# A change to a kernel

A Trainium2 kernel in raw Bass. Each change is traced through the code before it is run; then its result is given, and at the end why.

## The inputs

From the reference program:

~~~python
D_MODEL = 1024
BATCH = 1
SEQ = 512
DEPTH = 1
MIX_DIM = D_MODEL
RWKV_HEADS = 8
RWKV_HEAD_DIM = 64
RWKV_DIM = RWKV_HEADS * RWKV_HEAD_DIM
LORA_W = 64
LORA_A = 64
LORA_G = 128
DIFF_HEADS = 4
DIFF_HEAD_DIM = 64
DIFF_DIM = DIFF_HEADS * 2 * DIFF_HEAD_DIM
RWKV_COLS = 3 * RWKV_DIM + LORA_W + LORA_A + LORA_G
DIFF_COLS = 3 * DIFF_DIM
IN_COLS = RWKV_COLS + DIFF_COLS
Q_BLOCK = 128
D_FF = 2816
CONV_WIDTH = 3
DECAY_SCALE = math.exp(-0.5)
RWKV_LN_EPS = 64e-5
NORM_EPS = 1e-6
SUBLN_EPS = 1e-5
NEG_INF = -1e30
D_CONV = D_MODEL // 2
D_POOL = D_MODEL // 2
D_SC = D_MODEL // 2
CONV_A_K = 31
SC_K = 3
POOL_WINDOWS = (2, 4, 8, 16)
N_POOL_GROUPS = len(POOL_WINDOWS)
POOL_GROUP_DIM = D_POOL // N_POOL_GROUPS
POOL_OUT_DIM = D_MODEL // N_POOL_GROUPS
MAX_WINDOW = max(POOL_WINDOWS)
N_BRANCH = 3
PROJ_SPLITS = (D_CONV, 2 * D_CONV, 2 * D_CONV + D_POOL, 2 * D_CONV + D_POOL + D_SC,
               2 * D_CONV + D_POOL + 2 * D_SC, 2 * D_CONV + D_POOL + 3 * D_SC)
def setup_inputs(seed=0):
    out = dict(first_inputs(seed))
    for name, value in second_inputs(seed + 1).items():
        if name != "x":
            out[name + "_2"] = value
    return out
def setup_inputs(seed=0):
    import zlib
    import numpy as np
    out = dict(_drawn_inputs(seed))
    spreads = {}
    factors = {'k_k': 6.963,
     'ln_x_b': 4.177,
     'lambda_q1': 5.401,
     'conv_b': 2.723,
     'norm_mix_g_2': 3.634,
     'conv_a_b_2': 21.926,
     'ln_a_g_2': 34.076,
     'ln_a_b_2': 30.727,
     'pool_scale_2': 7.391,
     'norm_x_g_2': 8.0,
     'norm_mem_g_2': 8.0,
     'norm_ffn_g_2': 4.288,
     'b_rg_2': 29.867,
     'b_re_2': 49.485,
     'norm_f_g_2': 7.901}
    for name, (base, spread) in spreads.items():
        noise = np.random.default_rng([zlib.crc32(name.encode()), seed]).standard_normal(out[name].shape)
        drawn = base * np.exp(spread * noise) if base else spread * noise
        out[name] = __import__('jax').numpy.asarray(drawn.astype(out[name].dtype))
    for name, factor in factors.items():
        out[name] = (out[name] * factor).astype(out[name].dtype)
    return out
~~~

## The kernel

This version passes the check below. Parts that the changes do not touch are left out, as marked.

~~~python
import math
from contextlib import ExitStack
import concourse.bass as bass
from concourse import mybir
F32 = mybir.dt.float32
F32R = mybir.dt.float32r
ALU = mybir.AluOpType
ACT = mybir.ActivationFunctionType
AX = mybir.AxisListType
P = 128
D = 1024
S = 512
# ... lines 13 to 54 left out
CCOLS = [("ident", P), ("ones", P), ("blk", P), ("eps", 8), ("alibi", S), ("mask_nr", 2 * HD), ("mask_lv", LEVELS * HD),
         ("reset", S), ("spare", S), ("id64", HD), ("invcnt", 4 * POOL_PAD), ("rank", 4),
         ("upto", P), ("count", P), ("token", 2 * TT), ("base", 16)]
# ... lines 58 to 73 left out
def build(nc, xT, memT, wstream, params, consts, lora, poolw, normf, out):
    with ExitStack() as ctx:
# ... lines 76 to 114 left out
        R = at("R", [4, S], ar)
# ... lines 116 to 126 left out
        ring = top_of["raw"] + 16 * KB
# ... lines 128 to 176 left out
        YB = at("YB", [2, 4, S], ar + 40 * KB)
# ... lines 178 to 181 left out
        most = at("most", [2], ar + 57 * KB + 384)
# ... lines 183 to 186 left out
        rows_out = at("rows_out", [16], ar + 58 * KB + 64, mybir.dt.uint32)
# ... lines 188 to 203 left out
        PL = at("PL", [4, S], ar + 48 * KB)
# ... lines 205 to 215 left out
        def cs(name, a=0, b=None):
            o, w = CO[name]
            return cst[:, o + a:o + (w if b is None else b)]
# ... lines 219 to 221 left out
        ident, ones, blk = cs("ident"), cs("ones"), cs("blk")
# ... lines 223 to 232 left out
        names = ("lam_dot lora_act at_sc at_mx at_e at_p at_t at_te at_o at_sq at_ss at_sd at_done rk_up rk_upg "
# ... lines 234 to 239 left out
                 "f_toke f_mask f_count f_flag f_g f_idx f_tx f_xh f_xl f_silu f_hid f_ht f_hh f_hl f_ye "
# ... lines 241 to 332 left out
        def _(pool):
# ... lines 334 to 342 left out
            def fetch(g):
                for e in range(4):
                    pool.wait_ge(s["f_idx"], 4 * g + e + 1)
# ... lines 346 to 349 left out
            def give(g):
                for h in range(2):
                    for e in range(4):
                        pool.wait_ge(s["f_ye"], 8 * g + 4 * h + e // 2 + 4)
                        at_row = bass.IndirectOffsetOnAxis(rows_out[:, 4 * g + e:4 * g + e + 1], 0)
                        nc.gpsimd.indirect_dma_start(YT[h], at_row, YB[:, h, e, :], None).then_inc(s[f"y_out{h}"], 16)
# ... lines 356 to 362 left out
        def _(pe):
# ... lines 364 to 790 left out
            def slot_rows(g):
                for e in range(4):
                    if e == 0 or g == 0:
                        pe.wait_ge(s["f_g"], 4 * g + (e + 1 if g == 0 else 4))
                    if g == 0 and e >= 2:
                        pe.wait_ge(s["f_idx"], e - 1)
# ... lines 797 to 814 left out
                for k in range(4):
                    last = nc.tensor.transpose(acc[:, 2 + q % 2, k * P:(k + 1) * P],
                                               XT[:, 4 * half + k, t * P:(t + 1) * P], ident)
                last.then_inc(s["f_tok"], 1)
            def gathered(i, first=False, last_group=False):
                n0, t0 = B0["moe"], T0["moe"]
                if first:
                    pe.wait_ge(s["f_xl"], 4)
                def turn_hidden(b):
                    pe.wait_ge(s["f_hid"], i * 8 + (b + 1))
                    if b >= 2:
                        pe.wait_ge(s["f_hl"], i * 8 + (b - 1))
                    else:
                        pe.wait_ge(s["f_ye"], i * 8 + 1)
                    nc.tensor.transpose(mb[:, 2 + b % 2, 0:P], tmp[:, b % 2, P:2 * P], ident).then_inc(s["f_ht"], 1)
                for b in range(8):
                    if b >= 2:
                        pe.wait_ge(s["f_hid"], i * 8 + (b - 1))
                    e, slot = b // 2, (n0 + b) % RING
                    for k in range(KT):
                        if k % 4 == 0:
                            pe.wait_ge(split_done, i * 24 + (parts_to(n0 + b - 1) + k // 4 + 1))
                        if b % 2 == 0 and k % 4 == 0:
                            pe.wait_ge(s["f_xl"], i * 8 + (2 * e + k // 4 + 1))
                        last = mm3(acc[:, b % 2, 0:2 * P],
                                   (XH[:, k, e * P:(e + 1) * P], XL[:, k, e * P:(e + 1) * P]),
                                   (wh[:, slot, k].rearrange("p a b -> p (a b)"),
                                    wl[:, slot, k].rearrange("p a b -> p (a b)")), k == 0, k == KT - 1)
                        if k % 4 == 3:
                            last.then_inc(acc_ready, 1)
                    if b:
                        turn_hidden(b - 1)
                    if first and b < 4:
                        turn_slots(b // 2, (2 + b) % 4)
                    elif b % 2 and not last_group:
                        turn_slots(i + 1, e)
                    if first and b in (5, 7):
                        slot_rows(2 + b // 7)
                    if b % 2 and last_group:
                        for q in (b - 1, b):
                            pe.wait_ge(s["f_toke"], 8 + max(0, q - 1))
                            turn_rows(q)
                turn_hidden(7)
                if first:
                    pe.wait_ge(s["f_idx"], 16)
                for b in range(4):
                    slot = (n0 + 8 + b) % RING
                    for e in range(4):
                        if e % 2 == 0:
                            pe.wait_ge(split_done, i * 24 + (parts_to(n0 + 7 + b) + e // 2 + 1))
                        if b >= 2 and e % 2 == 0:
                            pe.wait_ge(s["f_ye"], i * 8 + (2 * (b - 2) + e // 2 + 2))
                        for x in (2 * e, 2 * e + 1):
                            if b == 0:
                                pe.wait_ge(s["f_hl"], i * 8 + (x + 1))
                            last = mm3(mb[:, 2 * (b % 2) + e // 2, (e % 2) * 2 * P:(e % 2 + 1) * 2 * P],
                                       (GHH[:, x, :], GHL[:, x, :]),
                                       (wh[:, slot, x].rearrange("p a b -> p (a b)"),
                                        wl[:, slot, x].rearrange("p a b -> p (a b)")), x % 2 == 0, x % 2 == 1)
                        if e % 2:
                            last.then_inc(acc_ready, 1)
            for q in range(8):
                t, half = q // 2, q % 2
                pe.wait_ge(s["rx_g"], 4 * half + 4)
                if q >= 2:
                    pe.wait_ge(s["f_toke"], q - 1)
                for k in range(4):
                    last = nc.tensor.transpose(mb[:, 2 + q % 2, k * P:(k + 1) * P],
                                               XTG[:, 4 * half + k, t * P:(t + 1) * P], ident)
                last.then_inc(s["f_tok"], 1)
            pe.wait_ge(s["f_mask"], 1)
            for t in range(TT + 1):
                for j in range(min(t + 1, TT)):
                    last = mm(mb[:, 0, t * 16:(t + 1) * 16], (uptor if j == t else onesr)[:, :],
                              chosen[:, :, j, :], start=(j == 0), stop=(j == min(t, TT - 1)))
            last.then_inc(s["f_count"], 1)
            slot_rows(0)
            pe.wait_ge(s["f_flag"], 1)
            crowded = pe.value_load(flag[0:1, 0:1])
            slot_rows(1)
# ... lines 895 to 901 stand in the diff
                group("moe", 3, 8, spread=spread_gate)
                pe.wait_ge(x_ready, 32 + KT)
                for q in range(8):
                    if q >= 2:
                        pe.wait_ge(s["xf_ready"], q - 1)
                    turn_rows(q)
            with pe.Else():
                gathered(0, first=True)
                with pe.Fori(1, 3) as i:
                    gathered(i)
                gathered(3, last_group=True)
        @block.scalar
        def _(act):
            actv = nc.scalar.activation
            chain_n = [0]
            def link(ins):
                chain_n[0] += 1
                ins.then_inc(achain, 1)
                act.wait_ge(achain, chain_n[0])
            def split_hi_half(n, h, value, tiles):
                slot = n % RING
                if h:
                    act.wait_ge(loaded_2nd[slot], value - 16 * (-(-(MOE - slot) // RING)))
                else:
                    act.wait_ge(loaded[slot], value)
                act.wait_ge(acc_ready, tiles + (h - 1))
                actv(wh[:, slot, 4 * h:4 * h + 4].rearrange("p a b c -> p (a b c)"),
                     raw[:, slot, h * BLK // 2:(h + 1) * BLK // 2], ACT.Copy).then_inc(hi_done, 1)
            def split_hi(n, value, tiles=None):
                if n >= MOE:
                    for h in range(2):
                        split_hi_half(n, h, value, tiles)
                    return
                act.wait_ge(loaded[n % RING], value)
                if tiles is not None:
                    act.wait_ge(acc_ready, tiles)
                actv(wh[:, n % RING].rearrange("p a b c -> p (a b c)"), raw[:, n % RING, :], ACT.Copy).then_inc(hi_done, 1)
            def ahead(n, i=None, half=None):
                n += 3
                if n >= NBLK:
                    return
                value, tiles = 16 * (n // RING + 1), TILES_TO[n - RING] if n >= RING else None
                if i is not None:
                    value, tiles = i * (16 * 12 // RING) + value, i * 24 + tiles
                if half is None:
                    split_hi(n, value, tiles)
                else:
                    split_hi_half(n, half, value, tiles)
            def take(t, e, func, bank, ring, scale=1.0):
                act.wait_ge(acc_ready, t + 1)
                if not isinstance(e, int) or e >= 4:
                    act.wait_ge(ev_used, e - 3)
                actv(ev[:, ring, 2:S + 2], acc[:, bank, :], func, scale=scale).then_inc(evac, 1)
            def take_s(t, e, func=ACT.Copy):
                take(t, e, func, t % 4, e % 4)
            def direct(t, dst, src, scale=1.0):
                act.wait_ge(acc_ready, t + 1)
                actv(dst, src, ACT.Copy, scale=scale).then_inc(evac, 1)
            def square(q, src):
                if q >= 2:
                    act.wait_ge(sq_used, q - 1)
                actv(sq[:, q % 2, 0:src.shape[-1]], src, ACT.Square).then_inc(sq_ready, 1)
            def norm_root(r, nt=TT, preload=True):
                if preload:
                    actv(sml[:, 60:61], cs("eps", 0, 1), ACT.Sqrt)
                if r in WIDE:
                    if r in SUMMED:
                        act.wait_ge(sq_used, KT * (r + 1))
                    else:
                        act.wait_ge(st_sum, OTHERS[r])
                    actv(sqa[:, :], mb[:, 0, :], ACT.Sqrt, bias=cs("eps", 0, 1), scale=1.0 / D).then_inc(sd_ready, 1)
                    return
                else:
                    act.wait_ge(st_sum, OTHERS[r])
                    sums = mb[:, 0, 0:nt]
                actv(sd[:, 0:nt], sums, ACT.Sqrt, bias=cs("eps", 0, 1), scale=1.0 / D).then_inc(sd_ready, 1)
            def operand_upper(r, k):
                act.wait_ge(s["op_n"], OPERANDS[r] + k + 1)
                actv(XH[:, k, :], tmp[:, k % 2, :], ACT.Copy).then_inc(s["op_hi"], 1)
            def raw_upper(r, m, gname):
# ... lines 982 to 1036 left out
            def head_root(h):
                act.wait_ge(s["at_ss"], h + 1)
                actv(hn, mb[:, 2, 0:TT], ACT.Sqrt, bias=cs("eps", 1, 2), scale=1.0 / P).then_inc(s["at_sd"], 1)
# ... lines 1040 to 1097 left out
            def var(ct):
                act.wait_ge(s["rk_var"], ct + 1)
                actv(vn, acc[:, 2, 0:2 * TT].rearrange("p (t h) -> p t h", h=2), ACT.Sqrt, bias=cs("eps", 2, 3),
# ... lines 1101 to 1190 left out
            for b in range(4):
# ... lines 1192 to 1202 left out
                elif b == 1:
                    actv(sml[:, 60:61], cs("eps", 0, 1), ACT.Sqrt)
                    act.wait_ge(s["la_var"], 1)
                    actv(hn, mb[:, 1, 0:TT], ACT.Sqrt, bias=cs("eps", 0, 1),
# ... lines 1207 to 1283 left out
            actv(sml[:, 60:61], cs("eps", 0, 1), ACT.Sqrt)
# ... lines 1285 to 1287 left out
            actv(sml[:, 61:62], cs("eps", 0, 1), ACT.Exp)
# ... lines 1289 to 1294 left out
            def gathered(i, first=False, last=False):
# ... lines 1296 to 1323 left out
                if last:
                    actv(sml[:, 63:64], cs("eps", 0, 1), ACT.Sqrt)
                for b in range(4):
# ... lines 1327 to 1330 left out
                    actv(YB[:, h, 0:2, c], mb[:, 2 * (b % 2), :].rearrange("p (e c) -> p e c", e=2),
                         ACT.Copy).then_inc(s["f_ye"], 1)
                    next_block(8 + b, 0)
                    act.wait_ge(acc_ready, i * 24 + (t0 + 16 + 2 * b + 2))
                    actv(YB[:, h, 2:4, c], mb[:, 2 * (b % 2) + 1, :].rearrange("p (e c) -> p e c", e=2),
                         ACT.Copy).then_inc(s["f_ye"], 1)
# ... lines 1337 to 1358 left out
            def row_sums(first, per):
                for t in range(TT):
# ... lines 1361 to 1363 left out
                    link(actv(fsd[:, t:t + 1], fss[:, t:t + 1], ACT.Sqrt, bias=cs("eps", 0, 1), scale=1.0 / D))
                    act.nop().then_inc(s["fs_ready"], 1)
            chained = chain_n[0]
            with act.If(crowded > 0):
# ... lines 1368 to 1372 left out
                actv(sml[:, 63:64], cs("eps", 0, 1), ACT.Sqrt)
# ... lines 1374 to 1380 left out
            with act.Else():
                act.nop().then_inc(s["f_ye"], 1)
                actv(sml[:, 62:63], cs("eps", 0, 1), ACT.Silu)
# ... lines 1384 to 1389 left out
        def _(dve):
            v = nc.vector
            state = {"sem": dchain, "base": 0, "n": 0}
            def link(ins):
                state["n"] += 1
                ins.then_inc(state["sem"], 1)
                dve.wait_ge(state["sem"], state["base"] + state["n"])
            def loop(count, per, body):
                b, n = state["base"], state["n"]
                with dve.Fori(0, count) as i:
                    state["base"], state["n"] = i * per + (b + n), 0
                    body(i)
                    assert state["n"] == per, state["n"]
                state["base"], state["n"] = b, n + count * per
# ... lines 1404 to 1519 left out
            def att_max(u):
# ... lines 1521 to 1526 left out
                for c in range(2):
                    link(v.scalar_tensor_tensor(out=SC[:, u % 2, c, 0:w], in0=cs("alibi", S - w, S), scalar=slope,
# ... lines 1529 to 1548 left out
            def decay(ct):
                if ct < 4:
# ... lines 1551 to 1554 left out
                    link(v.tensor_tensor_scan(W[:, 2, :], cs("reset"), W[:, 0, :], 0.0, ALU.mult, ALU.add))
# ... lines 1556 to 1608 left out
            def masked(dst, hh, x):
                mask = cs("mask_nr").unsqueeze(1).to_broadcast([P, TT, P])
# ... lines 1611 to 1614 left out
            def lv(l):
                return cs("mask_lv", l * HD, (l + 1) * HD).unsqueeze(1).to_broadcast([P, TT, HD])
            def nr(ct):
                for hh in range(2):
# ... lines 1619 to 1622 left out
                    v.tensor_tensor(Tm[:, hh], Qm[:, hh], cs("id64").unsqueeze(1).to_broadcast([P, TT, HD]),
# ... lines 1624 to 1639 left out
            def gh(ct):
                GT, ST, HS = GTt[ct % 2], STt[ct % 2], HSt[ct % 2]
                link(v.tensor_tensor(GT[:, :, :], cs("id64").unsqueeze(1).to_broadcast([P, NCH, HD]), pc_of(ct),
# ... lines 1643 to 1718 left out
            def group(name, i, hidden, last=False):
# ... lines 1720 to 1762 left out
                for m in range(KT):
# ... lines 1764 to 1769 left out
                    v.nop().then_inc(ev_used, 1)
# ... lines 1771 to 1774 left out
                    if last:
                        v.nop().then_inc(s["acc_added"] if name == "ffn" else x_ready, 1)
# ... lines 1777 to 1799 left out
            def tap(c):
# ... lines 1801 to 1804 left out
                else:
                    dve.wait_ge(dchain, state["base"] + taps_at[c])
# ... lines 1807 to 1844 left out
            for g in range(4):
# ... lines 1846 to 1857 left out
                link(v.tensor_tensor(tmp[:, 0, 0:POOL_PAD], cur[:, POOL_PAD:2 * POOL_PAD],
                                     cs("invcnt", g * POOL_PAD, (g + 1) * POOL_PAD), ALU.mult))
# ... lines 1860 to 1878 left out
            dve.wait_ge(dchain, state["base"] + state["n"])
# ... lines 1880 to 1906 left out
                t, e = T0["gate"] + 32 + m, E0["gate"] + 16 + m
                dve.wait_ge(evac, t + 1)
                v.tensor_tensor(tmp[:, m % 2, :], G0[:, m, :], ev[:, e % 4, 2:S + 2], ALU.mult).then_inc(ev_used, 1)
                dve.wait_ge(ev_used, e + 1)
                link(v.tensor_tensor(merged(m), merged(m), tmp[:, m % 2, :], ALU.add))
                split(merged(m), XH[:, m, :], XL[:, m, :], s["mg_ready"])
                if m % 4 == 3:
                    lows(B0["gate"] + 14 + m // 4 + 3)
            def add_tile(name, m):
                dve.wait_ge(evac, T0[name] + m + 1)
                link(v.tensor_tensor(XT[:, m, :], XT[:, m, :], ev[:, (E0[name] + m) % 4, 2:S + 2], ALU.add))
                v.nop().then_inc(ev_used, 1)
                v.nop().then_inc(x_ready, 1)
                if m % 2 and name != "xo":
                    lows(B0[name] + m // 2 + 3)
            for k in range(KT):
                add_squares(40 + k, N_MEM)
            add_tile("o", 0)
            add_tile("o", 1)
            norm_recip(5, 2)
            add_tile("o", 2)
            add_tile("o", 3)
            dve.wait_ge(rb_ready, 6)
            for k in range(KT):
                link(v.scalar_tensor_tensor(out=tmp[:, k % 2, 0:N_MEM], in0=MT[:, k, :], scalar=pr("norm_mem", k),
                                            in1=mb[:, 1, 0:N_MEM], op0=ALU.mult, op1=ALU.mult))
                split(tmp[:, k % 2, 0:N_MEM], MH[:, k, :], ML[:, k, :], s["mem_ready"])
            for m in range(4, KT):
                add_tile("o", m)
            for m in range(KT):
                add_squares(48 + m)
            def x_max(u):
                dve.wait_ge(s["xs_sc"], u + 1)
                link(v.tensor_reduce(mx[:, u % 4:u % 4 + 1], x_bank(u), AX.X, ALU.max))
                v.tensor_scalar(nmx[:, u % 4:u % 4 + 1], mx[:, u % 4:u % 4 + 1], -1.0, None,
                                ALU.mult).then_inc(s["xs_mx"], 1)
            def x_weights(u):
                dve.wait_ge(s["xs_e"], u + 1)
                link(v.reciprocal(rden[:, u % 4:u % 4 + 1], den[:, u % 4:u % 4 + 1]))
                if u >= 2:
                    dve.wait_ge(s["xs_t"], u - 1)
                v.tensor_scalar(PX[:, u % 2, :], EXx[:, u % 2, :], rden[:, u % 4:u % 4 + 1], None,
                                ALU.mult).then_inc(s["xs_p"], 1)
            lows(B0["kv"] + 1 + 3)
            norm_recip(6)
            lows(B0["kv"] + 2 + 3)
            dve.wait_ge(rb_ready, 7)
            for b in range(3, 8):
                lows(B0["kv"] + b + 3)
                if b < 7:
                    operand_pair(6, "norm_x", 2 * b - 6)
            lows(B0["q"] + 3 + 3)
            wide = tmp[:, :, :].rearrange("p a b -> p (a b)").rearrange("p (k c) -> p k c", k=KT)
            link(v.memset(wide, 0.0))
            for k in range(KT):
                o = PO["w_router"][0] + 20 * k
                link(v.tensor_scalar(wide[:, k, 0:20], par[:, o:o + 20], pr("norm_ffn", k), None, ALU.mult))
            split(wide, wrh[:, :, :], wrl[:, :, :], dchain)
            state["n"] += 1
            dve.wait_ge(dchain, state["base"] + state["n"])
            x_max(0)
            x_max(1)
            for u in range(4 * TT):
                x_weights(u)
                if u + 2 < 4 * TT:
                    x_max(u + 2)
                if u % TT == TT - 1:
                    h = u // TT
                    for j in range(2):
                        dve.wait_ge(s["xs_hi"], 2 * h + j + 1)
                        v.tensor_tensor(XL[:, 2 * h + j, :], acc[:, j, :], XH[:, 2 * h + j, :].bitcast(F32),
                                        ALU.subtract).then_inc(s["xs_done"], 1)
            def raw_lower(m):
                dve.wait_ge(s["rx_hi"], RAW[7] + m + 1)
                v.tensor_tensor(XRL[:, m, :], XT[:, m, :], XRH[:, m, :].bitcast(F32), ALU.subtract).then_inc(s["rx_lo"], 1)
            for m in range(KT):
                add_tile("xo", m)
                if m == 0:
                    link(v.tensor_copy(uptor[:, :], cs("upto")))
                    link(v.tensor_copy(onesr[:, :], ones))
                    link(v.tensor_copy(tokx[:, :, :, 0], cs("token").rearrange("p (t x) -> p t x", t=TT)[:, :, 0:1]
                                       .to_broadcast([P, TT, 4])))
                    link(v.memset(rows_in[:, :], 0))
                    link(v.memset(rows_out[:, :], 0))
                if m % 2:
                    raw_lower(m - 1)
                    raw_lower(m)
                    add_squares(56 + m - 1)
                    add_squares(56 + m)
                    if m < KT - 1:
                        lows(B0["xo"] + m // 2 + 3)
            for m in (6, 7):
                v.tensor_scalar(XTG[:, m, :], XT[:, m, :], pr("norm_ffn", m), None, ALU.mult).then_inc(s["rx_g"], 1)
            def route():
                r = lambda j: rt[:, j, :].rearrange("p (t c) -> p t c", t=TT)
                red = lambda j: rt[:, j, 0:TT]
                wide = lambda j: rt[:, j, 0:TT].unsqueeze(2).to_broadcast([P, TT, 4])
                rank = cs("rank").unsqueeze(1).to_broadcast([P, TT, 4])
                def best(p, eq, top, hot):
                    link(v.tensor_reduce(red(top), r(p), AX.X, ALU.max))
                    link(v.tensor_tensor(r(eq), r(p), wide(top), ALU.is_equal))
                    link(v.tensor_tensor(r(eq), r(eq), rank, ALU.mult))
                    link(v.tensor_reduce(red(23), r(eq), AX.X, ALU.max))
                    link(v.tensor_tensor(r(hot), r(eq), wide(23), ALU.is_equal))
                def softmax_in(src, to):
                    link(v.tensor_reduce(red(0), src, AX.X, ALU.max))
                    v.tensor_tensor(r(to), src, wide(0), ALU.subtract).then_inc(s["rt_sub"], 1)
                def softmax_out(p):
                    link(v.tensor_reduce(red(0), r(p), AX.X, ALU.add))
                    link(v.reciprocal(red(22), red(0)))
                    link(v.tensor_tensor(r(p), r(p), wide(22), ALU.mult))
                dve.wait_ge(s["rt_lg"], 2)
                dve.wait_ge(rs_ready, NARROW[7])
                link(v.tensor_tensor(lg[:, :, :], acc[:, :, 0:20], rs.unsqueeze(2).to_broadcast([P, TT, 20]), ALU.mult))
                link(v.tensor_tensor(lg[:, :, :], lg[:, :, :],
                                     pr("b_router", 0, 20).unsqueeze(1).to_broadcast([P, TT, 20]), ALU.add))
                softmax_in(lg[:, :, 0:4], 1)
                dve.wait_ge(s["rt_exp"], 2)
                softmax_out(2)
                best(2, 3, 4, 5)
                for t in range(TT):
                    link(v.tensor_tensor(rt3[:, t], lg[:, t, 4:20].rearrange("p (g e) -> p g e", g=4),
                                         rt[:, 5, 4 * t:4 * t + 4].unsqueeze(2).to_broadcast([P, 4, 4]), ALU.mult))
                link(v.tensor_reduce(r(10), rt3[:, :, :, :].rearrange("p t g e -> p t e g"), AX.X, ALU.add))
                softmax_in(r(10), 11)
                dve.wait_ge(s["rt_exp"], 3)
                softmax_out(12)
                best(12, 13, 14, 15)
                link(v.scalar_tensor_tensor(out=r(16), in0=r(15), scalar=-2.0, in1=r(12), op0=ALU.mult, op1=ALU.add))
                best(16, 13, 17, 18)
                link(v.tensor_tensor(red(19), red(14), red(17), ALU.add))
                link(v.reciprocal(red(20), red(19)))
                link(v.tensor_tensor(red(20), red(20), red(4), ALU.mult))
                link(v.tensor_tensor(r(6), r(15), r(18), ALU.add))
                v.tensor_tensor(chosen[:, :, :, :], r(6).unsqueeze(1).to_broadcast([P, 4, TT, 4]),
                                r(5).rearrange("p t g -> p g t").unsqueeze(3).to_broadcast([P, 4, TT, 4]),
                                ALU.mult).then_inc(s["f_mask"], 1)
                link(v.scalar_tensor_tensor(out=tokx[:, :, :, 1], in0=r(18), scalar=float(S),
                                            in1=cs("token").rearrange("p (t x) -> p t x", t=TT)[:, :, 1:2]
                                            .to_broadcast([P, TT, 4]), op0=ALU.mult, op1=ALU.add))
                lows(B0["moe"] + 2)
                dve.wait_ge(s["f_mask"], 1)
                link(v.tensor_tensor(r(6), r(6), r(12), ALU.mult))
                link(v.tensor_tensor(r(6), r(6), wide(20), ALU.mult))
                link(v.tensor_tensor(wtwo[:, 0, :], red(14), red(20), ALU.mult))
                link(v.tensor_tensor(wtwo[:, 1, :], red(17), red(20), ALU.mult))
                for g in range(4):
                    link(v.tensor_tensor(gateg[:, g], r(6), r(5)[:, :, g:g + 1].to_broadcast([P, TT, 4]), ALU.mult))
            def place_first():
                link(v.tensor_copy(pcur[:, :, :], posn[:, 0]))
                for e in range(5):
                    if e < 4:
                        v.tensor_tensor(G1[:, :, e, :], cs("count").unsqueeze(1).to_broadcast([P, TT, P]),
                                        pcur[:, :, e:e + 1].to_broadcast([P, TT, P]),
                                        ALU.is_equal).then_inc(s["f_g"], 1)
                    if e:
                        dve.wait_ge(s["f_count"], e + 1)
                        v.tensor_copy(rows_in[:, e - 1:e], mb[:, (e - 1) % 2, 2 * e - 2:2 * e - 1]).then_inc(s["f_idx"], 1)
            def place(g):
                link(v.tensor_copy(pcur[:, :, :], posn[:, g]))
                v.tensor_tensor(G1[:, :, :, :].rearrange("p t e c -> p (t e) c"),
                                cs("count").unsqueeze(1).to_broadcast([P, 16, P]),
                                pcur[:, :, :].rearrange("p t e -> p (t e)").unsqueeze(2).to_broadcast([P, 16, P]),
                                ALU.is_equal).then_inc(s["f_g"], 4)
            def give_rows(g, rows):
                link(v.scalar_tensor_tensor(out=place_of[:, 0:4], in0=rows, scalar=0.0, in1=cs("base", 4 * g, 4 * g + 4),
                                            op0=ALU.is_equal, op1=ALU.mult))
                return v.tensor_tensor(rows_out[:, 4 * g:4 * g + 4], place_of[:, 0:4], rows, ALU.add)
            def place_rows(g):
                dve.wait_ge(s["f_count"], 4 * g + 5)
                rows = mb[:, 1, 8 * g:8 * g + 8].rearrange("p (e x) -> p e x", x=2)
                v.tensor_copy(rows_in[:, 4 * g:4 * g + 4], rows[:, :, 0])
                give_rows(g, rows[:, :, 1]).then_inc(s["f_idx"], 4)
            def give_rows_first():
                for x in range(2):
                    link(v.tensor_copy(place_of[:, 4 + x:8:2], mb[:, x, 2 * x + 1:2 * x + 6:4]))
                link(give_rows(0, place_of[:, 4:8]))
            def slots_lower(i, e):
                pair = 0 if isinstance(i, int) and (i, e) == (0, 1) else 2
                for h in range(2):
                    dve.wait_ge(s["f_xh"], i * 8 + (2 * e + h + 1))
                    dst = slice(4 * h, 4 * h + 4), slice(e * P, (e + 1) * P)
                    v.tensor_tensor(XL[:, dst[0], dst[1]], acc[:, pair + h, :].rearrange("p (k c) -> p k c", k=4),
                                    XH[:, dst[0], dst[1]].bitcast(F32), ALU.subtract).then_inc(s["f_xl"], 1)
            def gathered(i, first=False, last=False):
                def hidden_lower(b):
                    dve.wait_ge(s["f_hh"], i * 8 + (b + 1))
                    v.tensor_tensor(GHL[:, b, :], mb[:, 2 + b % 2, 0:P], GHH[:, b, :].bitcast(F32),
                                    ALU.subtract).then_inc(s["f_hl"], 1)
                for b in range(8):
                    dve.wait_ge(s["f_silu"], i * 8 + (b + 1))
                    v.tensor_tensor(tmp[:, b % 2, P:2 * P], acc[:, b % 2, P:2 * P], tmp[:, b % 2, 0:P],
                                    ALU.mult).then_inc(s["f_hid"], 1)
                    low_moe(b + 3, i, (0,))
                    if b:
                        hidden_lower(b - 1)
                    low_moe(b + 3, i, (1,))
                    if first and b < 4:
                        slots_lower(b // 2, (2 + b) % 4)
                    elif b % 2 and not last:
                        slots_lower(i + 1, b // 2)
                    if first and b in (4, 6):
                        place(b // 2)
                    if first and b in (5, 7):
                        place_rows(b // 2)
                hidden_lower(7)
                for b in range(4):
                    low_moe(11 + b, i)
            def weighted(h, t):
                weights = 12 if h else -(-(NBLK - t) // RING)
                dve.wait_ge((loaded_2nd if h else loaded)[t], 16 * weights + 16)
                c = slice(h * S, (h + 1) * S)
                for x in range(2):
                    ins = v.scalar_tensor_tensor(out=XTK[:, t, c], in0=YG[h][:, t, x, :], scalar=wtwo[:, x, t:t + 1],
                                                 in1=XTK[:, t, c], op0=ALU.mult, op1=ALU.add)
                    if x == 0:
                        link(ins)
                if h:
                    ins.then_inc(s["xf_ready"], 1)
                else:
                    link(ins)
            def final(t):
                dve.wait_ge(s["fs_ready"], t + 1)
                link(v.reciprocal(fsd[:, t:t + 1], fsd[:, t:t + 1]))
                v.scalar_tensor_tensor(out=XTK[:, t, :], in0=XTK[:, t, :], scalar=fsd[:, t:t + 1], in1=NF[:, :],
                                       op0=ALU.mult, op1=ALU.mult).then_inc(s["final_ready"], 1)
            norm_recip(7)
            route()
            dve.wait_ge(s["f_count"], 1)
# ... lines 2136 to 2142 stand in the diff
            crowded = dve.value_load(flag[0:1, 0:1])
            give_rows_first()
            place(1)
            place_rows(1)
            slots_lower(0, 0)
# ... lines 2148 to 2161 stand in the diff
                loop(3, 16 + 8, lambda i: group("moe", i, 8))
                group("moe", 3, 8, last=True)
                for t in range(TT):
                    final(t)
            with dve.Else():
                before = dict(state)
                state.update(sem=s["fchain"], base=0, n=0)
                gathered(0, first=True)
                with dve.Fori(1, 3) as i:
                    gathered(i)
                gathered(3, last=True)
                for t in range(TT):
                    weighted(0, t)
                for t in range(TT):
                    weighted(1, t)
                    if t:
                        final(t - 1)
                final(TT - 1)
                state.update(before)
def pack(inputs):
    import numpy as np
    g = {n: np.asarray(a) for n, a in inputs.items()}
    W = {n: g[n][0] for n in ("w_in", "w_out", "w_up", "w_down", "w_in_2", "w_a_out_2", "w_c_out_2", "w_o_2",
                              "w_xq_2", "w_xkv_2", "w_xo_2", "w_e_gate_2", "w_e_up_2", "w_e_down_2")}
    def tile(w, c):
        t = w[:, c:c + P].reshape(-1, P, P).transpose(1, 0, 2)
        if t.shape[1] < KT:
            t = np.concatenate([t, np.zeros((P, KT - t.shape[1], P), t.dtype)], axis=1)
        return t
    tiles = []
    order = [12 * P, 13 * P] + [c * P for c in (4, 5, 6, 7, 0, 1, 2, 3, 8, 9, 10, 11)] \
        + [c * P for c in range(14, 26)]
    tiles += [tile(W["w_in"], c) for c in order]
    tiles += [tile(W["w_out"], m * P) for m in range(KT)]
    for a, b in ((0, 8), (8, 16), (16, 22)):
        for h in range(a, b):
            tiles += [tile(W["w_up"], h * P), tile(W["w_up"], D_FF + h * P)]
        tiles += [tile(W["w_down"][a * P:b * P], m * P) for m in range(KT)]
    w2 = W["w_in_2"]
    for c in range(4):
        tiles += [tile(w2, c * P), tile(w2, 512 + c * P)]
    for c in range(4):
        tiles += [tile(w2, o + c * P) for o in (2560, 1536, 2048)]
    tiles += [tile(w2, 1024 + c * P) for c in range(4)]
    def pair(w, m):
        return np.concatenate([tile(w, m * P)[:, :4], tile(w, (m + 1) * P)[:, :4]], axis=1)
    for q in range(2):
        tiles += [pair(W["w_c_out_2"], 4 * q), pair(W["w_c_out_2"], 4 * q + 2)]
        for m in range(4 * q, 4 * q + 4):
            tiles += [tile(w2, 3072 + x * D + m * P) for x in (2, 1)]
    tiles += [tile(w2, 3072 + m * P) for m in range(KT)]
    tiles += [pair(W["w_a_out_2"], m) for m in range(0, KT, 2)]
    tiles += [tile(W["w_o_2"], m * P) for m in range(KT)]
    tiles += [tile(W["w_xkv_2"], m * P) for m in range(2 * KT)]
    tiles += [tile(W["w_xq_2"], m * P) for m in range(KT)]
    tiles += [tile(W["w_xo_2"], m * P) for m in range(KT)]
    down = W["w_e_down_2"].reshape(-1, D)
    for q in range(4):
        for e in range(4 * q, 4 * q + 4):
            for c in range(2):
                tiles += [tile(W["w_e_gate_2"][e], c * P), tile(W["w_e_up_2"][e], c * P)]
        tiles += [tile(down[q * D:(q + 1) * D], m * P) for m in range(KT)]
    ws = np.stack(tiles).reshape(NBLK, 2, P, KT, P).transpose(0, 2, 3, 1, 4)
    ws = np.ascontiguousarray(ws).reshape(NBLK, P, BLK)
    def cols(a):
        return np.asarray(a).reshape(-1, P).T
    def rows(a):
        return np.broadcast_to(np.asarray(a).reshape(1, -1), (P, np.asarray(a).size))
    mu = cols(g["mu_shift"][0])
    cw, cb = g["conv_w"][0], g["conv_b"][0]
    conv = []
    for h in range(22):
        for o in (0, D_FF):
            conv += [cw[x, o + h * P:o + (h + 1) * P] for x in range(3)] + [cb[o + h * P:o + (h + 1) * P]]
    conv = np.stack(conv + [np.zeros(P, cw.dtype)] * 16, axis=1)
    ca = np.concatenate([g["conv_a_w_2"][0][:, c * P:(c + 1) * P].T for c in range(4)], axis=1)
    cc = np.concatenate([g["conv_c_w_2"][0][:, c * P:(c + 1) * P].T for c in range(4)], axis=1)
    router = np.concatenate([g["w_rg_2"][0], g["w_re_2"][0]], axis=1)
    router = router.reshape(KT, P, 20).transpose(1, 0, 2).reshape(P, KT * 20)
    par = {
# ... lines 2242 to 2261 left out
def constants():
# ... lines 2263 to 2270 left out
    tab = {
# ... lines 2272 to 2278 left out
        "base": 1 + 2 * S + i + P * np.arange(16)[None],
# ... lines 2280 to 2292 left out
~~~

## The check

Each version is built for the chip and then run in the instruction-level simulator with its race detector on. The run must end, and the outputs must be finite and agree with the reference within bounds. A version can fail by a data race, a semaphore race, a deadlock, NaN or inf, wrong values, a read of memory that it has not written, or a refusal by the build. The simulator fills memory that was never written with NaN and refuses most reads of bytes that still belong to an earlier tile.

## Change 1, to the kernel above

~~~diff
--- before.py
+++ after.py
@@ -895,7 +895,7 @@
             turn_slots(0, 0)
             turn_slots(0, 1)
             with pe.If(crowded > 0):
-                pe.wait_ge(s["f_idx"], 8)
+                pe.wait_ge(s["f_mask"], 2)
                 norm_spread(7)
                 with pe.Fori(0, 3) as i:
                     group("moe", i, 8, need=(xn_ready, 33), spread=spread_gate)
@@ -2136,7 +2136,7 @@
             v.tensor_tensor(posn[:, :, :, :], mb[:, 0, 0:TT * 16].rearrange("p (t g e) -> p g t e", t=TT, g=4),
                             chosen[:, :, :, :].bitcast(F32), ALU.mult)
             link(v.tensor_reduce(most[:, 0:1], mb[:, 0, TT * 16:TT * 16 + 16], AX.X, ALU.max))
-            link(v.tensor_scalar(most[:, 1:2], most[:, 0:1], P + 0.5, None, ALU.is_gt))
+            link(v.tensor_scalar(most[:, 1:2], most[:, 0:1], 0.5, None, ALU.is_gt))
             v.tensor_copy(flag[:, :], most[:, 1:2]).then_inc(s["f_flag"], 1)
             place_first()
             dve.wait_ge(s["f_flag"], 1)
@@ -2148,14 +2148,18 @@
             slots_lower(0, 1)
             dve.wait_ge(in_rest, 64)
             with dve.If(crowded > 0):
+                dve.wait_ge(s["f_idx"], 8)
+                v.nop().then_inc(s["f_mask"], 1)
                 dve.wait_ge(s["stored"], 16 * TT)
                 v.nop().then_inc(s["f_idx"], 8)
                 for g in range(4):
+                    if g == 3:
+                        link(v.memset(YB[:, :, :, :], 0.0))
+                        v.nop().then_inc(s["f_ye"], 33)
                     for e in range(4):
                         dve.wait_ge(s[f"in_row{e}"], 16 * g + 16)
                     if g < 3:
                         v.nop().then_inc(s["f_tx"], 4 if g else 2)
-                v.nop().then_inc(s["f_ye"], 33)
                 for h in range(2):
                     dve.wait_ge(s[f"y_out{h}"], 16 * 16)
                 operand(7, "norm_ffn")
~~~

### Trace

1. The diff, in order.
- PE, crowded arm: `pe.wait_ge(s["f_idx"], 8)` becomes `pe.wait_ge(s["f_mask"], 2)`.
- DVE: the limit for `most[:, 1:2]` goes from `P + 0.5` to `0.5`, so `flag` and `crowded` are affected on every engine.
- DVE, crowded arm: a wait for `f_idx` 8 and a nop adding 1 to `f_mask`.
- DVE, crowded arm: at `g == 3`, a linked memset of `YB` (2x4x512 fp32, 16 KiB at `ar + 40 * KB`), then the `f_ye` +33, which stood after the loop.

2. Which arm runs? `most[:, 0]` is the maximum of the 16 totals from the fifth count block. 512 tokens each choose experts, so some total is at least 1, and 1 > 0.5 holds. `flag` is 1 for any input. `If(crowded > 0)` is taken on every engine that loads it, and the gathered arm never runs. The dense arm runs `group("moe", ...)` over all experts, weighted through `spread_gate`, so the mathematical result is the same for unchosen experts with zero gates. Skipping the gathered arm removes no needed term.

3. Can `f_idx` reach 8? `place_first` gives 1 for each of e=1..4, total 4. `place_rows(1)` adds 4 on its last instruction, total 8. Its needed `f_count` comes from `slot_rows(1)`, which PE issues before the If. DVE therefore passes 8 and adds to `f_mask`. PE passes at 2. No cycle arises.

4. Can different increments meet an `f_mask` wait? The first +1 comes from `chosen`. DVE waits for 1 in `route`, then for `f_count` 1, which PE signals only after its own `f_mask` 1 wait. The second +1 is therefore later than both waits, and PE's wait for 2 needs both. The old PE wait for `f_idx` 8 no longer overlaps the +8 nop that takes it to 16.

5. Does PE lose an ordering by the new wait? `norm_spread(7)` may overwrite `mb`. The reads of `mb` in `give_rows_first` are linked; that in `place_rows(1)` precedes the instruction that brings `f_idx` to 8, and `give_rows` links its own first use. The new nop follows the wait for that 8, so PE inherits all these reads.

6. Pool progress. `fetch(2)` and `fetch(3)` need `f_idx` up to 16; 8+8 supplies it. `f_tx` gets 2, then 1, then 1 for g=0,1,2. The first `give(0)` wait is 4, the last is 24+4+1+4=33, and one +33 meets all. The order of `fetch(3)` and `give(0)` on Pool is left out. The new place signals `f_ye` after three fetch groups, before waiting for the fourth; if `give(0)` precedes `fetch(3)`, this lets Pool proceed, and if it follows, nothing changes. Each `y_out{h}` receives 4 groups x 4 DMAs x 16 = 256, exactly `16 * 16`.

7. Who writes `YB` before `give` reads? The memset does, with `link` waiting for completion before the nop adds 33. The operand is SBUF fp32 on VectorE, legal. Its overlap with the fetch destination would also break the gathered arm, where ACT fills `YB` while other groups are fetched. Later reuse of the region by the groups waits for both `y_out` totals. Earlier users, such as `PL`, are long past; the complete overlay list is left out, though `stored` precedes the memset.

8. Does the extra `link` break chain counts? It adds one to `dchain` and one to `state["n"]` once, outside `loop(3, 16 + 8, ...)`. The loop carries the current base and still counts 24 per trip. The else arm uses `fchain`. Counts agree.

9. What do groups 2 and 3 scatter to? Only `place(2)`, `place(3)` in the skipped arm would fill their `rows_out`; here they remain 0 from the memset. All their DMAs write row 0 of `YT[h]`, with repeated indices. The Trainium skill says a repeated destination in one scatter keeps one writer's data and that two DMAs on one queue are not ordered. Every writer carries zeros, and the printed reader of the result, `weighted`, is not in this arm. Values do not suffer. Whether the race detector resolves indirect rows finely enough to report this overlap is not shown; it remains the main risk.

10. Reads for groups 2 and 3 use `rows_in`, zeroed before, so row 0 is in bounds and repeated source reads are harmless.

11. Weighing: arm selection, semaphore totals, chain counts and `YB` initialisation all close. The riskiest new access is the `YB` memset, closed by `link` before `f_ye` and the `y_out` waits afterward. Row 0 overlap and unseen dense-arm lines leave doubt. The forecast is that the forced dense arm completes correctly.

Verdict before the run: it passes the check (chance of passing: 61 in 100).

### Result

The version failed with a data race.

~~~text
RaceCondition: Single-core race (core 0)
WRITE(YT0) without proper synchronization with prior op WRITE(YT0) that updates y_out0 to 144, but this WRITE only waited on y_out0 >= 0. Both are SDMA packets (numbered per (queue, engine) ring, over the whole run, in the order their producers registered them): prior is packets on SWDGE queue 0 (qPoolDynamic) engines 0,1,2,3,4,5,6,7,8,9,10,11,12,13,14,15 (#32 on engine 0); current is packets on SWDGE queue 0 (qPoolDynamic) engines 0,1,2,3,4,5,6,7,8,9,10,11,12,13,14,15 (#33 on engine 0): the two DMAs spray these bytes over their engines differently (or the simulator does not know which engine  [cut]
Prior Instruction I-663 :  PL DMACopy out=[dt.float32@YT0_set:[[512, 3073], [1, 512]]] in=[dt.float32@YB_126_set:[[4096, 128], [1, 512]], dt.uint32@rows_out_136_set+8:[[16, 128], [1, 1]], R[Pool_last_index_661]] queue=qPoolDynamic mode=Copy oob_is_err=True cce_op=AluOpType.bypass single_packet=False ant_dge_precooked=False  update:S[y_out0]+=16
Current Instruction I-667 :  PL DMACopy out=[dt.float32@YT0_set:[[512, 3073], [1, 512]]] in=[dt.float32@YB_126_set+512:[[4096, 128], [1, 512]], dt.uint32@rows_out_136_set+9:[[16, 128], [1, 1]], R[Pool_last_index_665]] queue=qPoolDynamic mode=Copy oob_is_err=True cce_op=AluOpType.bypass single_packet=False ant_dge_precooked=False  update:S[y_out0]+=16
~~~

## Trying a fix

Step 9 found this. The message's offsets `+8` and `+9` are group 2, e 0 and 1; 144 is the prior DMA's ninth increment of 16. The repair can supply distinct spare rows; seeding `rows_out` with `cs("base")` also covers duplicates inside one DMA, and group 3.

~~~diff
--- before.py
+++ after.py
@@ -1988,5 +1988,5 @@
                                        .to_broadcast([P, TT, 4])))
                     link(v.memset(rows_in[:, :], 0))
-                    link(v.memset(rows_out[:, :], 0))
+                    link(v.tensor_copy(rows_out[:, :], cs("base")))
                 if m % 2:
                     raw_lower(m - 1)
~~~

Columns 8 to 15 keep `base`, rows 2049 to 3072, distinct per partition and column and inside the 3073 rows; groups 0 and 1 are overwritten by `give_rows`. The copy replaces one linked instruction, so `dchain` counts hold, and its integers convert exactly. The neighbouring copies already read the same constants. What remains is the forced dense arm after the scatters, whose left-out lines may hide a second fault; passing is the likelier outcome. Chance of passing: 66 in 100.

The patched version passed the check.

The pass confirms that distinct destination rows remove the reported race and that the forced dense arm completes within bounds; the patched version was not run on a chip. The patch cures the fault, adds no wait and gives up no part of the change. The same line also seeds the crowded arm as it stood before the change. The forecast rests on a definition of `i` in `"base"` that is left out, likely the partition index.

## Why change 1 failed

The rule comes from the order of DMAs: a write after an earlier write is not ordered even within one ring, so scatters that share a row need a completion wait or an explicit Pool drain between them, or different rows. `give` has no `y_out` wait between its scatters. Before the change the kernel passed, so the limit `P + 0.5` must have kept the checked inputs in the arm that calls `place_rows(2)` and `place_rows(3)`.

On a chip the DMAs are equally unordered, by the Trainium skill. However, the linked memset of `YB` precedes the `f_ye` +33, so every writer of row 0 carries zeros, and the printed reader, `weighted`, is in the other arm. The result there (not run) does not depend on the order: only the checker objects.

The trace in hindsight. Step 9 found the lines: "All their DMAs write row 0 of `YT[h]`". It then argued from equal data that "Values do not suffer", which holds, and left the detector's view as "not shown" while calling it "the main risk". Step 11 wrongly named the `YB` memset as the riskiest new access and weighed the row 0 overlap as doubt rather than as the leading fault. The run shows that the check rejects unordered writes of two DMAs to the same DRAM bytes even when the data are equal.

The definition of `"base"` also showed the design: spare rows that differ by column and, likely, by partition. Columns 8 to 15 did not receive them in this arm.

Step 7 partly closed the `YB` overlap by saying that it "would also break the gathered arm". That leans on other code with other timing. The failure does not concern it, and the patched version keeps that memset.

The semaphore totals of steps 3, 4 and 8 recount correctly, as do the `f_idx`, `f_ye` and `y_out` totals of step 6. Step 6 is wrong on `f_tx`: `4 if g else 2` gives 2, then 4, then 4 for g=0, 1, 2, not 2, 1, 1. Step 9 also names the wrong helper: `place(g)` fills `pcur` and `G1`, while `place_rows(g)` fills `rows_out` through `give_rows`. Neither slip bears on the race.

To carry over. When a change forces a branch that skips the code filling a scatter's index columns, work out which rows the leftover indices name and whether a wait separates the DMAs. Equal data in unordered writes of two DMAs may spare the result, but this race detector still rejects them.
